# A change to a kernel

A Trainium2 kernel in raw Bass. Each change is traced through the code before it is run; then its result is given, and at the end why.

## The inputs

From the reference program:

~~~python
D_MODEL = 1024
BATCH = 1
SEQ = 256
DEPTH = 1
CHUNK = 64
HEAD_DIM = 64
N_RWKV_HEADS = 8
N_FOX_HEADS = 8
D_RWKV = N_RWKV_HEADS * HEAD_DIM
D_FOX = N_FOX_HEADS * HEAD_DIM
D_MIX = D_RWKV + D_FOX
DECAY_LORA = 64
AAA_LORA = 64
GATE_LORA = 128
R_OFF = 0
K_OFF = D_RWKV
V_OFF = 2 * D_RWKV
WD_OFF = 3 * D_RWKV
AD_OFF = WD_OFF + DECAY_LORA
GD_OFF = AD_OFF + AAA_LORA
RWKV_COLS = GD_OFF + GATE_LORA
FOX_COLS = 4 * D_FOX + N_FOX_HEADS
D_IN = RWKV_COLS + FOX_COLS
Q_BLOCK = 128
N_EXPERTS = 32
TOP_K = 4
D_EXPERT = D_MODEL
SWIGLU_ALPHA = 1.702
SWIGLU_LIMIT = 7.0
EXPERT_BLOCK = 256
NORM_EPS = 1e-6
GN_EPS = 64e-5
N_MOD = 6
kernel_name = 'hybrid_rwkv7_fox_moe_adaln_block'
_drawn_inputs = setup_inputs
def setup_inputs(seed: int = 0):
    key = jax.random.key(seed)
    ks = jax.random.split(key, 32)
    f32 = jnp.float32
    L = DEPTH
    nrm = lambda k, shape, s: jax.random.normal(k, shape, f32) * s
    gain = lambda k, shape: 1.0 + 0.05 * jax.random.normal(k, shape, f32)
    return {
        'x': nrm(ks[0], (BATCH, SEQ, D_MODEL), 1.0),
        'c': nrm(ks[1], (BATCH, D_MODEL), 1.0),
        'w_ada': nrm(ks[2], (L, D_MODEL, N_MOD * D_MODEL), D_MODEL ** -0.5),
        'b_ada': nrm(ks[3], (L, N_MOD * D_MODEL), 0.02),
        'norm1_g': gain(ks[4], (L, D_MODEL)),
        'w_in': nrm(ks[5], (L, D_MODEL, D_IN), D_MODEL ** -0.5),
        'mu_shift': jax.random.uniform(ks[6], (L, RWKV_COLS), f32),
        'w0': jax.random.uniform(ks[7], (L, D_RWKV), f32, -6.0, -1.0),
        'w2': nrm(ks[8], (L, DECAY_LORA, D_RWKV), 0.5 * DECAY_LORA ** -0.5),
        'a0': nrm(ks[9], (L, D_RWKV), 0.5),
        'a2': nrm(ks[10], (L, AAA_LORA, D_RWKV), AAA_LORA ** -0.5),
        'g2': nrm(ks[11], (L, GATE_LORA, D_RWKV), GATE_LORA ** -0.5),
        'k_k': 0.85 + nrm(ks[12], (L, D_RWKV), 0.05),
        'k_a': gain(ks[13], (L, D_RWKV)),
        'r_k': nrm(ks[14], (L, N_RWKV_HEADS, HEAD_DIM), 0.1),
        'gn_w': gain(ks[15], (L, D_RWKV)),
        'gn_b': nrm(ks[16], (L, D_RWKV), 0.02),
        'b_f': jax.random.uniform(ks[17], (L, N_FOX_HEADS), f32, 1.0, 5.0),
        'q_norm_g': gain(ks[18], (L, HEAD_DIM)),
        'k_norm_g': gain(ks[19], (L, HEAD_DIM)),
        'o_norm_g': gain(ks[20], (L, HEAD_DIM)),
        'w_out': nrm(ks[21], (L, D_MIX, D_MODEL), D_MIX ** -0.5),
        'norm2_g': gain(ks[22], (L, D_MODEL)),
        'w_router': nrm(ks[23], (L, D_MODEL, N_EXPERTS), D_MODEL ** -0.5),
        'b_router': nrm(ks[24], (L, N_EXPERTS), 0.01),
        'w_gate_up': nrm(ks[25], (L, N_EXPERTS, D_MODEL, 2 * D_EXPERT), D_MODEL ** -0.5),
        'b_gate_up': nrm(ks[26], (L, N_EXPERTS, 2 * D_EXPERT), 0.02),
        'w_down': nrm(ks[27], (L, N_EXPERTS, D_EXPERT, D_MODEL), D_EXPERT ** -0.5),
        'b_down': nrm(ks[28], (L, N_EXPERTS, D_MODEL), 0.02),
        'final_g': gain(ks[29], (D_MODEL,)),
    }
def setup_inputs(seed=0):
    import zlib
    import numpy as np
    out = dict(_drawn_inputs(seed))
    spreads = {}
    factors = {'gn_w': 2.972,
     'gn_b': 4.077,
     'q_norm_g': 4.365,
     'k_norm_g': 4.3,
     'b_router': 3.106,
     'b_gate_up': 6.822,
     'b_down': 8.0}
    for name, (base, spread) in spreads.items():
        noise = np.random.default_rng([zlib.crc32(name.encode()), seed]).standard_normal(out[name].shape)
        drawn = base * np.exp(spread * noise) if base else spread * noise
        out[name] = jnp.asarray(drawn.astype(out[name].dtype))
    for name, factor in factors.items():
        out[name] = (out[name] * factor).astype(out[name].dtype)
    return out
~~~

## The kernel

This version passes the check below. Parts that the changes do not touch are left out, as marked.

~~~python
import concourse.bass as bass
from concourse import mybir
from contextlib import ExitStack
F32 = mybir.dt.float32
F32R = mybir.dt.float32r
I32 = mybir.dt.int32
I8 = mybir.dt.int8
U32 = mybir.dt.uint32
ALU = mybir.AluOpType
ACT = mybir.ActivationFunctionType
AX = mybir.AxisListType
P = 128
D = 1024
KT = D // P
T = 256
TT = T // P
HD = 64
NH = 8
NF = NH * HD // P
NC = 512
# ... lines 21 to 23 left out
NE = 32
TOPK = 4
CT = 4
CAP = P // CT
NQ = D // CT
MAXB = T // CAP
KSTEPS = 5
NI = NE + T * TOPK // CAP
# ... lines 32 to 35 left out
NOUT = D // NC
# ... lines 37 to 40 left out
STEPS = 2 * (len(LEVELS) - 1)
SRING = 3
WO_BANK = (4, 7, 2, 3)
RING_ORDER = (1, 3, 4, 5, 2, 0)
ORDER = (12, 13, 14, 15, 4, 5, 6, 7, 0, 1, 2, 3, 8, 9, 10, 11, 16, 17, 18, 19, 20, 21, 22, 23, 28, 29, 30, 24, 25, 26, 27)
NORM_EPS = 1e-6
# ... lines 47 to 57 left out
def build(nc, x, c, w_ada, b_ada, norm1_g, w_in, mu_shift, w0, w2, a0, a2, g2, k_k, k_a, r_k, gn_w,
          gn_b, b_f, q_norm_g, k_norm_g, o_norm_g, w_out, norm2_g, w_router, b_router, w_gate_up,
          b_gate_up, w_down, b_down, final_g, out, dbg=None):
    ctx = ExitStack()
    with ctx:
        sems = {}
        def S(name):
            if name not in sems:
                sems[name] = ctx.enter_context(nc.semaphore(name))
            return sems[name]
# ... lines 68 to 81 left out
        ident = both("ident", [P, P])
        items = both("items", [1, NI + 3], I32)
        n_items = both("n_items", [1, 2], I32)
        last_item = both("last_item", [1, NE], I32)
        first_item = both("first_item", [1, NE + 1], I32)
        pos = both("pos", [P, TT, NE])
        gates = both("gates", [P, TT, NE])
        slots = both("slots", [P, CAP])
        base = both.at
# ... lines 91 to 93 left out
        aT = moe("aT", [P, 4, 2, CAP])
# ... lines 95 to 97 left out
        onehot = moe("onehot", [P, TT, CAP])
        gatehot = moe("gatehot", [P, TT, CT, CAP])
        scat = moe("scat", [P, T])
# ... lines 101 to 103 left out
        bias_i = moe("bias_i", [P, 4, 4])
        assert moe.at <= base + 25 * SLOT
        def at_slot(n, name, shape, dt=F32, off=0):
            return place(name, shape, dt, base + n * SLOT + off)[0]
# ... lines 108 to 165 left out
        ones = tail("ones", [P, P])
# ... lines 167 to 199 left out
        x1 = at_slot(4, "x1", [P, TT, D])
        gate1 = at_slot(6, "gate1", [P, D])
        shift2 = at_slot(7, "shift2", [P, D])
        scale2 = at_slot(8, "scale2", [P, D])
        n2g = at_slot(9, "n2g", [P, D])
        h2 = at_slot(10, "h2", [P, TT, D])
# ... lines 206 to 212 stand in the diff
        top8 = rt("top8", [P, TT, 8])
        idx8 = rt("idx8", [P, TT, 8], U32)
        idxf = rt("idxf", [P, TT, 8])
        texp = rt("texp", [P, TT, TOPK])
        tsum = rt("tsum", [P, TT])
        gk = rt("gk", [P, TT, TOPK, NE])
        sel = rt("sel", [P, TT, NE])
        cnt = rt("cnt", [P, NE])
        ge = rt("ge", [P, MAXB, NE])
# ... lines 222 to 235 stand in the diff
        x1q = at_slot(22, "x1q", [P, D])
        yo = at_slot(4, "yo", [P, TT, D])
        yq = at_slot(6, "yq", [P, D])
        ss3 = at_slot(7, "ss3", [P, 2])
        rs3 = at_slot(7, "rs3", [P, 2], off=64)
        mod_d = nc.dram_tensor("mod_rows", [4 * D], F32, kind="Internal").ap()
        x1_d = nc.dram_tensor("x1_rows", [T, D], F32, kind="Internal").ap()
        bank = [ctx.enter_context(nc.psum_tensor(f"bank{i}", [P, NC], F32)) for i in range(8)]
# ... lines 244 to 294 left out
        def _(sp):
            sp.dma_start(x_sb[:, :, :], x[0].rearrange("(t p) n -> p t n", p=P)).then_inc(S("x_in"), 16)
            for n, (kind, j) in enumerate(stream):
# ... lines 298 to 302 left out
                w = min(NC, src.shape[1] - j * NC)
                sp.dma_start(raw[:, slot_of(n), :, 0:w], wview(src)[:, :, j * NC:j * NC + w])\
# ... lines 305 to 307 left out
            for cc in range(EC):
                sp.wait_ge(*ring_free[RING_ORDER[cc // 2]])
                if cc < KT:
                    load_gu(sp, 0, cc, 0)
# ... lines 312 to 318 stand in the diff
            sp.wait_ge(S("items_ready"), 5)
            with sp.Fori(0, NE // 2 - 1) as q:
                for p in range(2):
                    e = 2 * q + 1 + p
                    before = sp.value_load(last_item[0:1, bass.ds(e - 1, 1)], min_val=0, max_val=NI)
# ... lines 324 to 339 left out
            sp.dma_start(gate2, mod_d[3 * D:4 * D].partition_broadcast(P)).then_inc(S("end_in"), 16)
# ... lines 341 to 345 left out
        def _(pool):
            made = [0]
            def step(ins):
                made[0] += 1
                ins.then_inc(S("pool_step"), 1)
                pool.wait_ge(S("pool_step"), made[0])
            g = nc.gpsimd
            def keep(t, pattern, base_, mult, op=ALU.is_ge, fill=0.0):
                step(g.affine_select(out=t, in_=t, compare_op=op, fill=fill, base=base_,
                                     pattern=pattern, channel_multiplier=mult))
# ... lines 356 to 358 left out
            g.memset(ones[:, :], 1.0).then_inc(S("consts"), 1)
# ... lines 360 to 367 left out
            for half in range(2):
                rows = slice(half * HD, half * HD + HD)
# ... lines 370 to 373 left out
            g.tensor_tensor(center[:, :], center[:, :], ident[:, :], ALU.add).then_inc(S("consts"), 1)
            step(g.memset(lev[:, :, :], 0))
            step(g.memset(levT[:, :, :], 0))
            for n, m in enumerate(LEVELS):
                nb = P // (2 * m)
                for t, half, lo_, hi_ in ((lev, 0, m, 2 * m - 1), (levT, 1, 0, m - 1)):
                    v = t[:, n, :].rearrange("p (b w) -> p b w", w=2 * m)[:, :, half * m:half * m + m]
                    step(g.memset(v, 1))
                    keep(v, [[-2 * m, nb], [0, m]], -lo_, 1)
                    keep(v, [[2 * m, nb], [0, m]], hi_, -1)
            for half in range(2):
# ... lines 385 to 391 stand in the diff
                g.tensor_copy(t[:, :, :], identd[:, :].unsqueeze(1).to_broadcast([P, NU, BLK])).then_inc(S("T_ident"), 1)
            pool.wait_ge(S("y_mm"), 3)
            pool.wait_ge(S("mod_out"), 16)
            pool.dma_start(x1[:, :, :], x[0].rearrange("(t p) n -> p t n", p=P)).then_inc(S("late_in"), 16)
            for n, t in enumerate((gate1, shift2, scale2)):
                pool.dma_start(t[:, :], mod_d[n * D:(n + 1) * D].partition_broadcast(P))\
# ... lines 398 to 404 stand in the diff
            step(g.memset(stri[:, :], 1.0))
# ... lines 406 to 412 stand in the diff
            pool.wait_ge(S("x1_out"), 16)
            def weigh(i):
                e_i = pool.value_load(items[0:1, bass.ds(i + 1, 1)], min_val=0, max_val=NE - 1)
                pool.wait_ge(S("onehot_ready"), i + 1)
                if not isinstance(i, int):
                    pool.wait_ge(S("st_mm"), i)
                for t in range(TT):
                    ins = g.tensor_tensor(gatehot[:, t, :, :], onehot[:, t, :].unsqueeze(1).to_broadcast([P, CT, CAP]),
                                          gates[:, t, bass.ds(e_i, 1)].unsqueeze(2).to_broadcast([P, CT, CAP]),
                                          ALU.mult)
                ins.then_inc(S("gatehot_ready"), 1)
            pool.wait_ge(S("items_ready"), 5)
            n_it = pool.value_load(n_items[0:1, 0:1], min_val=0, max_val=NI - NE) + NE
            pool.wait_ge(S("moe_free"), 1)
# ... lines 427 to 430 left out
        def _(act_e):
# ... lines 432 to 454 left out
            for t in range(TT):
                a.activation(xsq[:, t, :], x_sb[:, t, :], ACT.Square, accum_out=ss[:, t:t + 1])\
                 .then_inc(S("ss_ready"), 1)
            act_e.wait_ge(S("ms_ready"), 1)
            a.activation(rs[:, :], ss[:, :], ACT.Sqrt).then_inc(S("rms_ready"), 1)
# ... lines 460 to 462 left out
            a.activation(first4[:, :], bank[4][:, :], ACT.Copy).then_inc(S("quarters_ready"), 1)
# ... lines 464 to 491 left out
            def root(t, cols, k):
                act_e.wait_ge(S("hms"), k)
                a.activation(t[:, 0:cols], t[:, 0:cols], ACT.Sqrt).then_inc(S("hrms"), 1)
# ... lines 495 to 523 left out
            def take_tm(n):
# ... lines 525 to 527 left out
                a.activation(dst, bank[b][:, :], ACT.Copy).then_inc(S("tm_ev"), 1)
# ... lines 529 to 537 left out
            for cc in range(TT):
                act_e.wait_ge(S("mv_mm"), cc + 1)
                a.activation(MV[:, cc, :], bank[2 + cc][:, :], ACT.Copy).then_inc(S("mv_ev"), 1)
            take_tile(23)
            root(qkinv, 2 * T, 2)
            def take_x(s):
# ... lines 544 to 546 left out
                rows = slice(0, P) if s < STEPS - 2 else slice(HD, P)
                a.activation(XT_[rows, s % 2, :], bank[4][rows, :], ACT.Copy).then_inc(S("x_ev"), 1)
# ... lines 549 to 560 left out
            def soften(h):
                act_e.wait_ge(S("smax"), h + 1)
                for t in range(TT):
                    cols = slice(0, P) if t == 0 else slice(P, 3 * P)
# ... lines 565 to 567 left out
            def take_prT(h):
# ... lines 569 to 571 left out
                a.activation(prT[:, h % 2, :], bank[5][:, 0:3 * P], ACT.Copy).then_inc(S("prT_ready"), 1)
# ... lines 573 to 579 left out
            a.activation(last8[:, :], bank[3][:, :], ACT.Copy).then_inc(S("quarters_ready"), 1)
            take_prT(3)
            for n, (dst, b) in enumerate(((TMV[:, 0, :], 4), (TMV[:, 1, :], 6), (TA[:, :], 7))):
                act_e.wait_ge(S("tx_mm"), n + 1)
                a.activation(dst, bank[b][:, :], ACT.Copy).then_inc(S("tx_ev"), 1)
# ... lines 585 to 590 left out
            a.activation(mrows[:, :], bank[3][0:NROWS, :], ACT.Copy).then_inc(S("mrows_ready"), 1)
            act_e.wait_ge(S("mrows_ready"), 1)
            act_e.dma_start(mod_d.rearrange("(r n) -> r n", n=NC), mrows[:, :]).then_inc(S("mod_out"), 16)
# ... lines 594 to 597 left out
            for t in range(2):
                act_e.wait_ge(S("y_mm"), 2 + t)
                a.activation(yT[:, 2 * t:2 * t + 2, :], bank[(7, 4)[t]][:, :].rearrange("p (m t) -> p m t", m=2),
                             ACT.Copy).then_inc(S("yT_ready"), 1)
# ... lines 602 to 606 left out
            for m in range(NF):
                act_e.wait_ge(S("sums_mm"), 13)
                i = a.activation(yT[:, m, :], bank[(7, 4)[m // 2]][:, (m % 2) * T:(m % 2) * T + T], ACT.Copy,
# ... lines 610 to 612 left out
            for t in range(2):
                a.activation(osq[:, 2 * t:2 * t + 2, :], bank[2 + t][:, :].rearrange("p (m t) -> p m t", m=2),
                             ACT.Square).then_inc(S("osq"), 1)
# ... lines 616 to 636 stand in the diff
                    act_e.wait_ge(S("scattered"), i + 1)
                a.activation(evy[:, :], bank[1][:, 0:NQ], ACT.Copy).then_inc(S("y_ev"), 1)
            def take_gu(i):
# ... lines 640 to 642 left out
                a.activation(evg[:, :], bank[0][:, :], ACT.Copy).then_inc(S("gu_ev"), 1)
            def take_xg(i):
                act_e.wait_ge(S("xg_mm"), i + 1)
                a.activation(xg[:, :], bank[3][:, 0:NQ], ACT.Copy).then_inc(S("xg_ready"), 1)
# ... lines 647 to 650 left out
            def take_scat(i):
                act_e.wait_ge(S("st_mm"), i + 1)
                act_e.wait_ge(S("scattered"), i + 1)
                a.activation(scat[:, :], bank[3][:, T:2 * T], ACT.Copy).then_inc(S("scat_ready"), 1)
# ... lines 655 to 657 left out
            def item(i):
                take_gu(i)
                take_xg(i + 1)
# ... lines 661 to 673 stand in the diff
                take_y(i - 1)
                item(i)
            take_y(n_it - 1)
            for t in range(TT):
                act_e.wait_ge(S("xo_ready"), t + 1)
                if t:
# ... lines 680 to 686 stand in the diff
            v = nc.vector
            made = [0]
            def step(ins):
                made[0] += 1
                ins.then_inc(S("dve_step"), 1)
                dve.wait_ge(S("dve_step"), made[0])
            def ts(out_, in_, s1, s2, op0, op1=None):
                return v.tensor_scalar(out_, in_, s1, s2, op0, op1) if op1 is not None \
                    else v.tensor_scalar(out_, in_, s1, None, op0)
            def stt(out_, in0, s, in1, op0, op1):
                return v.scalar_tensor_tensor(out=out_, in0=in0, scalar=s, in1=in1, op0=op0, op1=op1)
# ... lines 698 to 703 left out
            dve.wait_ge(S("ss_ready"), TT)
            ts(ss[:, :], ss[:, :], 1.0 / D, NORM_EPS, ALU.mult, ALU.add).then_inc(S("ms_ready"), 1)
            dve.wait_ge(S("rms_ready"), 1)
            step(v.reciprocal(rs[:, :], rs[:, :]))
            for t in range(TT):
                ts(x_sb[:, t, :], x_sb[:, t, :], rs[:, t:t + 1], None, ALU.mult).then_inc(S("xn_ready"), 1)
            dve.wait_ge(S("csig"), 1)
            dve.wait_ge(S("consts"), 2)
            tt(csw[:, :, CAP - 1], csil[:, :], colof('c', 0, 8), ALU.mult).then_inc(S("csw_ready"), 1)
            v.tensor_reduce(sumsel[:, :], ident[:, :].rearrange("p (q c) -> p c q", q=CT)[:, 0:NROWS, :], AX.X,
                            ALU.add).then_inc(S("csw_ready"), 1)
            dve.wait_ge(S("csw_ready"), 2)
            v.tensor_copy(hback[:, :].rearrange("p (h c) -> p h c", h=2),
                          sumsel[:, 0:2].unsqueeze(2).to_broadcast([P, 2, HD])).then_inc(S("hback_ready"), 1)
# ... lines 718 to 777 left out
            ts(kinv[:, :], bank[2][:, 0:T], 1e-24, None, ALU.max).then_inc(S("hms"), 1)
# ... lines 779 to 823 left out
            for g in range(2):
# ... lines 825 to 828 left out
                for half in range(2):
                    rows = slice(half * HD, half * HD + HD)
# ... lines 831 to 872 left out
            def weigh(h):
# ... lines 874 to 884 left out
                ts(rmax[:, h % 2, :], rmax[:, h % 2, :], -1.0, None, ALU.mult).then_inc(S("smax"), 1)
# ... lines 886 to 914 left out
            ts(yinv[:, :], bank[6][:, 0:T], 1.0 / HD, GN_EPS, ALU.mult, ALU.add).then_inc(S("hms"), 1)
            step(tt(yT[:, :, :], yT[:, :, :], g_f[:, :, :], ALU.mult))
            dve.wait_ge(S("sums_mm"), 15)
            ts(oinv[:, :], bank[5][:, 0:T], 1.0 / HD, NORM_EPS, ALU.mult, ALU.add).then_inc(S("hms"), 1)
# ... lines 919 to 928 left out
            tt(mix_r[:, :, :], yT[:, :, :], bonus[:, :, :], ALU.add).then_inc(S("mixr_ready"), 1)
            dve.wait_ge(S("sums_mm"), 19)
            for t in range(2):
                i = tt(mix_f[:, t::2, :], mix_f[:, t::2, :], pairs_of((1, 5)[t]), ALU.mult)
# ... lines 933 to 960 stand in the diff
            for t in range(TT):
                i = v.max(top8[:, t, :], logits[:, t, :])
            step(i)
# ... lines 964 to 1009 stand in the diff
                    self.i, self.at = i, {}
                def step(self, name, ins):
                    self.at[name] = len(self.at) + 1
                    ins.then_inc(S("item_step"), 1)
                def wait(self, name):
                    dve.wait_ge(S("item_step"), self.i * K + self.at[name])
            def select(i):
                e_i = dve.value_load(items[0:1, bass.ds(i + 1, 1)], min_val=0, max_val=NE - 1)
                for t in range(TT):
                    ins = ts(onehot[:, t, :], slots[:, :], pos[:, t, bass.ds(e_i, 1)], None, ALU.is_equal)
                ins.then_inc(S("onehot_ready"), 1)
            def pick_tokens(i, body):
                body.step("slots", ts(slots[:, :], slots[:, :], float(CAP), None, ALU.add))
                body.wait("slots")
# ... lines 1024 to 1031 left out
            def join(i, body):
# ... lines 1033 to 1036 left out
                tt(ups[:, :, :, :], turned[:, :, 2:4, :],
                   bias_i[:, :, 2:4].unsqueeze(3).to_broadcast([P, 4, 2, CAP]), ALU.add).then_inc(S("tr_ev"), 1)
            def act(i, body):
                body.wait("gate")
                ts(gated[:, :, :, :], gated[:, :, :, :], LIMIT, None, ALU.min).then_inc(S("gate_ready"), 1)
                dve.wait_ge(S("tr_ev"), i + 2)
# ... lines 1043 to 1048 left out
                tt(aT[:, :, :, :], sig[:, :, :, :], ups[:, :, :, :], ALU.mult).then_inc(S("aT_ready"), 1)
            def item(i):
                body = Body(i)
                pick_tokens(i, body)
                pick_bias(i, body)
# ... lines 1054 to 1060 stand in the diff
                item(i)
            dve.wait_ge(S("end_in"), 16 * 3)
            dve.wait_ge(S("scattered"), n_it + 1)
            for t in range(TT):
                for half in range(NOUT):
                    cols = slice(half * NC, (half + 1) * NC)
                    i = tt(yo[:, t, cols], bank[4 + 2 * t + half][:, :], gate2[:, cols], ALU.mult)
                step(i)
# ... lines 1069 to 1075 stand in the diff
        @block.tensor
        def _(pe):
            mm, tr = nc.tensor.matmul, nc.tensor.transpose
            pe.wait_ge(S("consts"), 1)
            pe.wait_ge(S("rows_in"), 16 * NROWDMA)
            tr(bank[5][:, 0:NROW], rowv[:, :], ident[0:NROW, 0:NROW]).then_inc(S("rowsT"), 1)
# ... lines 1082 to 1125 left out
            def back_heads(src, at, banks, before):
                for half in range(2):
                    for t in range(2):
                        m = 2 * half + t
                        rows = slice(m * CAP, (m + 1) * CAP)
# ... lines 1131 to 1139 left out
            for q in range(6):
                if q >= 3:
                    pe.wait_ge(S("lora_ev"), q - 2)
                for t in range(2):
                    m = 2 * (q % 2) + t
                    o = bank[5 + q % 3][:, t * T:(t + 1) * T]
                    cols = slice(m * P, (m + 1) * P)
# ... lines 1147 to 1215 left out
            for g in range(2):
                for n in range(GU8):
                    for half in range(2):
                        rows = slice(half * HD, half * HD + HD)
# ... lines 1220 to 1226 left out
            def level_x(s):
# ... lines 1228 to 1231 left out
                for n in range(GU8):
                    u = GU8 * g + n
                    for half in range(2):
                        rows = slice(half * HD, half * HD + HD)
# ... lines 1236 to 1242 left out
            def level_t(s):
# ... lines 1244 to 1246 left out
                for n in range(GU8):
                    u = GU8 * g + n
                    at = slice(n * BLK, (n + 1) * BLK)
                    if whole:
                        for half in range(2):
                            rows = slice(half * HD, half * HD + HD)
                            mm(bank[6][rows, at], TdT[rows, u, :], XT_[rows, s % 2, at], start=True, stop=True)
                        for half in range(2):
                            rows = slice(half * HD, half * HD + HD)
# ... lines 1256 to 1287 left out
            def scores(h):
                m, rows = tile_of(h)
# ... lines 1290 to 1306 left out
            def attend(h):
                m, rows = tile_of(h)
# ... lines 1309 to 1315 left out
            def apply_t(n):
                cc, rhs, b = ((0, MV[:, 0, :], 4), (1, MV[:, 1, :], 6), (1, A0t[:, :], 7))[n]
                for h in range(NH):
                    cols = slice(h * HD, (h + 1) * HD)
# ... lines 1320 to 1322 left out
            def apply_rest(n):
                cc, rhs, b = ((0, MV[:, 0, :], 4), (1, MV[:, 1, :], 6), (1, A0t[:, :], 7))[n]
                pe.wait_ge(S("tx_half"), n + 1)
                for h in range(NH):
                    cols = slice(h * HD, (h + 1) * HD)
                    i = mm(bank[b][HD:P, cols], TdT[HD:P, cc * NH + h, :], rhs[HD:P, cols], start=False, stop=h == NH - 1)
                i.then_inc(S("tx_mm"), 1)
            def outputs(u, last_):
                cc, h = u // NH, u % NH
                m, rows = tile_of(h)
# ... lines 1333 to 1357 left out
            mm(bank[3][0:NROWS, :], ident[0:NROWS, 0:NROWS], brows[:, :], start=False, stop=True).then_inc(S("mod_mm"), 1)
            turn_probs(4)
            pe.wait_ge(S("tx_ev"), 1)
            for h in range(NH):
                m, rows = tile_of(h)
# ... lines 1363 to 1368 left out
            for h in range(NH):
                m, rows = tile_of(h)
# ... lines 1371 to 1387 left out
            for u in range(NH, NU):
                m, rows = tile_of(u % NH)
# ... lines 1390 to 1403 left out
            head_sums(osq, 5)
            pe.wait_ge(S("inv_ready"), 3)
            back_heads(yinv, 0, (6, 0), 15)
# ... lines 1407 to 1413 stand in the diff
                    i = mm(bank[WO_BANK[n]][:, :], src, raw[:, slot_of(where[('out', j)]), 4 * part + k, :],
                           start=part == 0 and k == 0, stop=part == 1 and k == 3)
                return i
            pe.wait_ge(S("mixr_ready"), 1)
            for n in range(4):
                if n == 2:
                    pe.wait_ge(S("mixf_ready"), 1)
# ... lines 1421 to 1461 stand in the diff
                    pe.wait_ge(S("xT_ready"), i)
                    pe.wait_ge(S("scat_ready"), i)
                for t in range(TT):
                    for j in range(CT):
                        g = mm(bank[3][j * CAP:(j + 1) * CAP, 0:NQ], onehot[:, t, :],
                               h2[:, t, j * NQ:(j + 1) * NQ], start=t == 0, stop=t == TT - 1)
                g.then_inc(S("xg_mm"), 1)
            def turn_tokens(i):
                pe.wait_ge(S("xg_ready"), i + 1)
                for b in range(NQ // P):
                    g = tr(bank[3][:, b * P:(b + 1) * P], xg[:, b * P:(b + 1) * P], ident[:, :])
                g.then_inc(S("xT_mm"), 1)
# ... lines 1474 to 1480 left out
            def gate_up(i, u, p, q):
                pe.wait_ge(S(f"gu_loaded{u}_{p}"), 16 * (q + 1))
                if u == 0:
                    pe.wait_ge(S("xT_ready"), i + 1)
                    pe.wait_ge(S("gu_ev"), i + 1)
# ... lines 1486 to 1489 left out
            def down(i, e):
                pe.wait_ge(S("aT_ready"), i + 2)
                pe.wait_ge(S("y_ev"), i + 2)
# ... lines 1493 to 1500 left out
            def turn(i):
                pe.wait_ge(S("gu_ev"), i + 2)
                pe.wait_ge(S("tr_ev"), i + 1)
# ... lines 1504 to 1506 left out
            def scatter(i):
                pe.wait_ge(S("y_ev"), i + 3)
                pe.wait_ge(S("scat_ready"), i + 2)
# ... lines 1510 to 1513 left out
            def scatter_part(part, last_):
                for j in range(CT):
                    t = (j + part) % TT
                    rows = slice(j * CAP, (j + 1) * CAP)
# ... lines 1518 to 1528 stand in the diff
                    e, first = 2 * q + p, after
                    after = pe.value_load(first_item[0:1, bass.ds(e + 1, 1)], min_val=0, max_val=NI)
                    with pe.Fori(first, after) as i:
                        gate_up(i, 0, p, q)
                        before = pe.value_load(items[0:1, bass.ds(i, 1)], min_val=0, max_val=NE - 1)
# ... lines 1534 to 1565 left out
~~~

## The check

Each version is built for the chip and then run in the instruction-level simulator with its race detector on. The run must end, and the outputs must be finite and agree with the reference within bounds. A version can fail by a data race, a semaphore race, a deadlock, NaN or inf, wrong values, a read of memory that it has not written, or a refusal by the build. The simulator fills memory that was never written with NaN and refuses most reads of bytes that still belong to an earlier tile.

## Change 1, to the kernel above

~~~diff
--- before.py
+++ after.py
@@ -206,7 +206,7 @@
         h2T = at_slot(12, "h2T", [P, KT, T])
         bgu = at_slot(14, "bgu", [NE, 2 * D])
         wr = at_slot(0, "wr", [P, KT, NE])
-        bdn = at_slot(1, "bdn", [NE, D])
+        bdn = at_slot(1, "bdn", [P, D])
         rt = Region(base + 2 * SLOT)
         brt = rt("brt", [P, NE])
         logits = rt("logits", [P, TT, NE])
@@ -222,14 +222,15 @@
         nblk = rt("nblk", [P, NE])
         binc = rt("binc", [P, NE])
         bexc = rt("bexc", [P, NE])
-        gT = rt("gT", [NE, T])
+        gT = rt("gT", [P, T])
         stri = rt("stri", [P, P])
         iota_e = rt("iota_e", [P, NE])
-        iota_i = rt("iota_i", [1, NI + 3])
-        icmp = at_slot(19, "icmp", [1, NI + 3, NE])
+        iota_p = rt("iota_p", [P, 1])
+        icmp = rt("icmp", [P, NE])
+        least = rt("least", [P, MAXB])
         biasT = at_slot(16, "biasT", [P, NE, 4, 4])
         xtmp = at_slot(19, "xtmp", [P, TT, NC])
-        isum = rt("isum", [1, NI + 3])
+        isum = rt("isum", [P, 1])
         ss2 = rt("ss2", [P, 2])
         rs2 = rt("rs2", [P, 2])
         assert rt.at <= base + 4 * SLOT
@@ -312,7 +313,7 @@
                 else:
                     load_dn(sp, 0, cc - KT)
             free = {17: (S("wo_mm"), 4), 6: (S("h2_ready"), TT), 8: (S("h2_ready"), TT), 14: (S("bias_T"), 1),
-                    12: (S("router_mm"), 1), 4: (S("x1_out"), 16), 0: (S("init_mm"), 1), 2: (S("moe_free"), 1)}
+                    12: (S("router_mm"), 1), 4: (S("x1_out"), 16), 0: (S("init_mm"), 1), 2: (S("items_ready"), 5)}
             for u, n in enumerate(ODD):
                 sp.wait_ge(*free[n])
                 load_gu(sp, 1, u, 1)
@@ -385,7 +386,7 @@
                 rows = slice(half * HD, half * HD + HD)
                 step(g.tensor_copy(levd[rows, :, :], lev[rows, 0:len(LEVELS) - 1, rows]))
                 step(g.tensor_copy(levdT[rows, :, :], levT[rows, 0:len(LEVELS) - 1, rows]))
-            g.iota(slots[:, :], pattern=[[1, CAP]], base=0, channel_multiplier=0,
+            g.iota(slots[:, :], pattern=[[1, CAP]], base=1, channel_multiplier=0,
                    allow_small_or_imprecise_dtypes=True).then_inc(S("consts"), 1)
             g.memset(LR[:, :, :, :], 0.0).then_inc(S("LR_zero"), 1)
             for t in (Td, TdT):
@@ -398,7 +399,8 @@
                     .then_inc(S("late_in"), 16)
             pool.dma_start(n2g[:, :], norm2_g[0].partition_broadcast(P)).then_inc(S("late_in"), 16)
             pool.dma_start(wr[:, :, :], wview(w_router[0])).then_inc(S("late2_in"), 16)
-            pool.dma_start(bdn[:, :], b_down[0]).then_inc(S("late2_in"), 16)
+            for q in range(CT):
+                pool.dma_start(bdn[q * NE:(q + 1) * NE, :], b_down[0]).then_inc(S("late2_in"), 16)
             pool.dma_start(brt[:, :], b_router[0].partition_broadcast(P)).then_inc(S("late2_in"), 16)
             pool.wait_ge(S("mixf_ready"), 1)
             pool.dma_start(bgu[:, :], b_gate_up[0]).then_inc(S("late2_in"), 16)
@@ -406,7 +408,10 @@
             keep(stri[:, :], [[1, P]], -1, -1)
             g.iota(iota_e[:, :], pattern=[[1, NE]], base=0, channel_multiplier=0,
                    allow_small_or_imprecise_dtypes=True).then_inc(S("late_consts"), 1)
-            g.iota(iota_i[:, :], pattern=[[1, NI + 3]], base=-1, channel_multiplier=0,
+            step(g.iota(least[:, :], pattern=[[CAP, MAXB]], base=0, channel_multiplier=0,
+                        allow_small_or_imprecise_dtypes=True))
+            g.memset(least[:, 0:1], -1.0).then_inc(S("late_consts"), 1)
+            g.iota(iota_p[:, :], pattern=[[0, 1]], base=-1, channel_multiplier=1,
                    allow_small_or_imprecise_dtypes=True).then_inc(S("late_consts"), 1)
             pool.wait_ge(S("x1_ready"), 4)
             pool.dma_start(x1_d.rearrange("(t p) n -> p t n", p=P), x1[:, :, :]).then_inc(S("x1_out"), 16)
@@ -616,21 +621,26 @@
             root(yinv, T, 3)
             root(oinv, T, 4)
             for t in range(TT):
-                act_e.wait_ge(S("x1_ready"), 3 + t)
+                act_e.wait_ge(S("x1_ready"), 2 * t + 2)
                 if t:
                     act_e.wait_ge(S("ss_ready"), TT + t)
                 a.activation(x1q[:, :], x1[:, t, :], ACT.Square, accum_out=ss2[:, t:t + 1])\
                  .then_inc(S("ss_ready"), 1)
-            act_e.wait_ge(S("ms_ready"), 2)
-            a.activation(rs2[:, :], ss2[:, :], ACT.Sqrt).then_inc(S("rms_ready"), 1)
-            for n in range(4):
-                act_e.wait_ge(S("h2_T"), n + 1)
-                a.activation(h2T[:, 2 * n:2 * n + 2, :], bank[2 + n][:, :].rearrange("p (k t) -> p k t", k=2),
+                act_e.wait_ge(S("ms_ready"), 2 + t)
+                a.activation(rs2[:, t:t + 1], ss2[:, t:t + 1], ACT.Sqrt).then_inc(S("rms_ready"), 1)
+                if t == 0:
+                    for n in range(2):
+                        act_e.wait_ge(S("h2_T"), n + 1)
+                        a.activation(h2T[:, 4 * n:4 * n + 4, 0:P], bank[n][:, :].rearrange("p (k t) -> p k t", k=4),
+                                     ACT.Copy).then_inc(S("h2T_ready"), 1)
+            for n in range(2):
+                act_e.wait_ge(S("h2_T"), n + 3)
+                a.activation(h2T[:, 4 * n:4 * n + 4, P:T], bank[2 + n][:, :].rearrange("p (k t) -> p k t", k=4),
                              ACT.Copy).then_inc(S("h2T_ready"), 1)
             act_e.wait_ge(S("tdiff"), 1)
             a.activation(texp[:, :, :], texp[:, :, :], ACT.Exp).then_inc(S("texp_ready"), 1)
             act_e.wait_ge(S("gT_mm"), 1)
-            a.activation(gT[:, :], bank[3][0:NE, 0:T], ACT.Copy).then_inc(S("gT_ready"), 1)
+            a.activation(gT[:, :], bank[3][:, 0:T], ACT.Copy).then_inc(S("gT_ready"), 1)
             def take_y(i):
                 act_e.wait_ge(S("dn_mm"), 4 * (i + 1) + 4)
                 if not isinstance(i, int) or i >= 0:
@@ -661,13 +671,13 @@
                 take_xT(i + 1)
                 take_scat(i)
                 sigmoid(i)
-            act_e.wait_ge(S("items_ready"), 5)
-            n_it = act_e.value_load(n_items[0:1, 0:1], min_val=0, max_val=NI - NE) + NE
             act_e.wait_ge(S("moe_free"), 1)
-            act_e.wait_ge(S("init_mm"), 1)
             act_e.wait_ge(S("x1_out"), 16)
             take_xg(0)
             take_xT(0)
+            act_e.wait_ge(S("init_mm"), 1)
+            act_e.wait_ge(S("items_ready"), 5)
+            n_it = act_e.value_load(n_items[0:1, 0:1], min_val=0, max_val=NI - NE) + NE
             take_y(-1)
             item(0)
             with act_e.Fori(1, n_it) as i:
@@ -680,7 +690,7 @@
                     act_e.wait_ge(S("ss_ready"), 2 * TT + t)
                 a.activation(yq[:, :], yo[:, t, :], ACT.Square, accum_out=ss3[:, t:t + 1])\
                  .then_inc(S("ss_ready"), 1)
-            act_e.wait_ge(S("ms_ready"), 3)
+            act_e.wait_ge(S("ms_ready"), 4)
             a.activation(rs3[:, :], ss3[:, :], ACT.Sqrt).then_inc(S("rms_ready"), 1)
         @block.vector
         def _(dve):
@@ -933,28 +943,38 @@
             i.then_inc(S("mixf_ready"), 1)
             dve.wait_ge(S("late_in"), 16 * 5)
             step(stt(scale2[:, :], scale2[:, :], 1.0, n2g[:, :], ALU.add, ALU.mult))
-            for j in range(NOUT):
-                for t in range(TT):
-                    n = 2 * j + t
-                    cols = slice(j * NC, (j + 1) * NC)
-                    dve.wait_ge(S("wo_mm"), n + 1)
-                    step(tt(xtmp[:, t, :], bank[WO_BANK[n]][:, :], gate1[:, cols], ALU.mult))
-                    tt(x1[:, t, cols], x1[:, t, cols], xtmp[:, t, :], ALU.add).then_inc(S("x1_ready"), 1)
-            dve.wait_ge(S("ss_ready"), 2 * TT)
-            ts(ss2[:, :], ss2[:, :], 1.0 / D, NORM_EPS, ALU.mult, ALU.add).then_inc(S("ms_ready"), 1)
-            dve.wait_ge(S("rms_ready"), 2)
-            step(v.reciprocal(rs2[:, :], rs2[:, :]))
-            for t in range(TT):
-                step(stt(h2[:, t, :], x1[:, t, :], rs2[:, t:t + 1], scale2[:, :], ALU.mult, ALU.mult))
-                tt(h2[:, t, :], h2[:, t, :], shift2[:, :], ALU.add).then_inc(S("h2_ready"), 1)
+            def add_mix(n):
+                t, j = n // 2, n % 2
+                cols = slice(j * NC, (j + 1) * NC)
+                dve.wait_ge(S("wo_mm"), n + 1)
+                step(tt(xtmp[:, j, :], bank[WO_BANK[n]][:, :], gate1[:, cols], ALU.mult))
+                tt(x1[:, t, cols], x1[:, t, cols], xtmp[:, j, :], ALU.add).then_inc(S("x1_ready"), 1)
+            def scale_rows(t):
+                dve.wait_ge(S("x1_ready"), 2 * t + 2)
+                step(tt(h2[:, t, :], x1[:, t, :], scale2[:, :], ALU.mult))
+                dve.wait_ge(S("ss_ready"), TT + 1 + t)
+                ts(ss2[:, t:t + 1], ss2[:, t:t + 1], 1.0 / D, NORM_EPS, ALU.mult, ALU.add).then_inc(S("ms_ready"), 1)
+                dve.wait_ge(S("rms_ready"), 2 + t)
+                step(v.reciprocal(rs2[:, t:t + 1], rs2[:, t:t + 1]))
+            def shift_rows(t):
+                stt(h2[:, t, :], h2[:, t, :], rs2[:, t:t + 1], shift2[:, :], ALU.mult, ALU.add)\
+                    .then_inc(S("h2_ready"), 1)
+            add_mix(0)
+            add_mix(1)
+            scale_rows(0)
+            add_mix(2)
+            shift_rows(0)
+            add_mix(3)
+            scale_rows(1)
+            shift_rows(1)
             dve.wait_ge(S("bias_T"), 1)
             bT = bank[7][:, :].rearrange("p (s e) -> p s e", e=NE)
             for j in range(4):
                 i = ts(biasT[:, :, :, j].rearrange("p e b -> p b e"), bT[:, 4 * j:4 * j + 4, :], float(j // 2),
                        None, ALU.add)
             i.then_inc(S("biasT_ready"), 1)
-            dve.wait_ge(S("late2_in"), 16 * 4)
-            dve.wait_ge(S("late_consts"), 2)
+            dve.wait_ge(S("late2_in"), 16 * 7)
+            dve.wait_ge(S("late_consts"), 3)
             dve.wait_ge(S("router_mm"), 1)
             step(tt(logits[:, :, :], bank[6][:, 0:TT * NE].rearrange("p (t e) -> p t e", t=TT),
                     brt[:, :].unsqueeze(1).to_broadcast([P, TT, NE]), ALU.add))
@@ -964,46 +984,51 @@
             for t in range(TT):
                 i = v.max_index(idx8[:, t, :], top8[:, t, :], logits[:, t, :])
             step(i)
-            v.tensor_copy(idxf[:, :, :], idx8[:, :, :])
+            step(v.tensor_copy(idxf[:, :, :], idx8[:, :, :]))
             tt(texp[:, :, :], top8[:, :, 0:TOPK], top8[:, :, 0:1].to_broadcast([P, TT, TOPK]), ALU.subtract)\
                 .then_inc(S("tdiff"), 1)
+            for t in range(TT):
+                i = tt(gk[:, t, :, :], iota_e[:, :].unsqueeze(1).to_broadcast([P, TOPK, NE]),
+                       idxf[:, t, 0:TOPK].unsqueeze(2).to_broadcast([P, TOPK, NE]), ALU.is_equal)
+            step(i)
+            v.tensor_reduce(sel[:, :, :], gk[:, :, :, :].rearrange("p t k e -> p t e k"), AX.X, ALU.add)\
+                .then_inc(S("sel_ready"), 1)
             dve.wait_ge(S("texp_ready"), 1)
             step(v.tensor_reduce(tsum[:, :], texp[:, :, :], AX.X, ALU.add))
             step(v.reciprocal(tsum[:, :], tsum[:, :]))
             step(tt(texp[:, :, :], texp[:, :, :], tsum[:, :].unsqueeze(2).to_broadcast([P, TT, TOPK]), ALU.mult))
             for t in range(TT):
-                for k in range(TOPK):
-                    i = ts(gk[:, t, k, :], iota_e[:, :], idxf[:, t, k:k + 1], texp[:, t, k:k + 1],
-                           ALU.is_equal, ALU.mult)
+                i = tt(gk[:, t, :, :], gk[:, t, :, :],
+                       texp[:, t, :].unsqueeze(2).to_broadcast([P, TOPK, NE]), ALU.mult)
             step(i)
-            step(v.tensor_reduce(gates[:, :, :], gk[:, :, :, :].rearrange("p t k e -> p t e k"), AX.X, ALU.add))
-            ts(sel[:, :, :], gates[:, :, :], 0.0, None, ALU.is_gt).then_inc(S("sel_ready"), 1)
+            v.tensor_reduce(gates[:, :, :], gk[:, :, :, :].rearrange("p t k e -> p t e k"), AX.X, ALU.add)\
+                .then_inc(S("sel_ready"), 1)
+            v.memset(aT[:, :, :, :], 0.0).then_inc(S("aT_ready"), 1)
+            v.memset(scat[:, :], 0.0).then_inc(S("scat_ready"), 1)
+            v.memset(bias_i[:, :, :], 0.0).then_inc(S("moe_free"), 1)
             dve.wait_ge(S("rank_mm"), 1)
-            step(v.tensor_copy(cnt[:, :], bank[2][:, 2 * NE:3 * NE]))
-            for j in range(MAXB):
-                i = ts(ge[:, j, :], cnt[:, :], float(CAP * j), None, ALU.is_gt if j else ALU.is_ge)
-            step(i)
+            step(tt(ge[:, :, :], bank[2][:, 2 * NE:3 * NE].unsqueeze(1).to_broadcast([P, MAXB, NE]),
+                    least[:, :].unsqueeze(2).to_broadcast([P, MAXB, NE]), ALU.is_gt))
             step(v.tensor_reduce(nblk[:, :], ge[:, :, :].rearrange("p j e -> p e j"), AX.X, ALU.add))
             step(v.tensor_tensor_scan(binc[:, :], ones[:, 0:NE], nblk[:, :], 0.0, ALU.mult, ALU.add))
             step(tt(bexc[:, :], binc[:, :], nblk[:, :], ALU.subtract))
-            step(ts(bexc[:, :], bexc[:, :], float(CAP), None, ALU.mult))
-            step(tt(pos[:, :, :], bank[2][:, 0:TT * NE].rearrange("p (t e) -> p t e", t=TT),
-                    bexc[:, :].unsqueeze(1).to_broadcast([P, TT, NE]), ALU.add))
+            step(stt(pos[:, :, :], bexc[:, :].unsqueeze(1).to_broadcast([P, TT, NE]), float(CAP),
+                     bank[2][:, 0:TT * NE].rearrange("p (t e) -> p t e", t=TT), ALU.mult, ALU.add))
             step(stt(pos[:, :, :], pos[:, :, :], 1.0, sel[:, :, :], ALU.add, ALU.mult))
-            step(ts(pos[:, :, :], pos[:, :, :], -1.0, None, ALU.add))
-            step(tt(icmp[:, :, :], binc[0:1, :].unsqueeze(1).to_broadcast([1, NI + 3, NE]),
-                    iota_i[:, :].unsqueeze(2).to_broadcast([1, NI + 3, NE]), ALU.is_le))
-            step(v.tensor_reduce(isum[:, :], icmp[:, :, :], AX.X, ALU.add))
-            ts(items[:, :], isum[:, :], float(NE - 1), None, ALU.min).then_inc(S("items_ready"), 1)
+            for t in range(TT):
+                i = ts(onehot[:, t, :], slots[:, :], pos[:, t, 0:1], None, ALU.is_equal)
+            i.then_inc(S("onehot_ready"), 1)
+            step(ts(icmp[:, :], binc[:, :], iota_p[:, 0:1], None, ALU.is_le))
+            step(v.tensor_reduce(isum[:, :], icmp[:, :], AX.X, ALU.add))
+            ts(isum[:, :], isum[:, :], float(NE - 1), None, ALU.min).then_inc(S("sel_ready"), 1)
             ts(last_item[:, :], binc[0:1, :], -1.0, None, ALU.add).then_inc(S("items_ready"), 1)
             ts(n_items[:, :], binc[0:1, NE - 1:NE].to_broadcast([1, 2]), float(-NE), None, ALU.add).then_inc(S("items_ready"), 1)
             v.memset(first_item[:, 0:1], 0).then_inc(S("items_ready"), 1)
             v.tensor_copy(first_item[:, 1:NE + 1], binc[0:1, :]).then_inc(S("items_ready"), 1)
+            dve.wait_ge(S("rank_mm"), 2)
+            v.tensor_copy(items[:, :], bank[2][0:1, 3 * P:3 * P + NI + 3]).then_inc(S("items_ready"), 1)
             dve.wait_ge(S("items_ready"), 5)
             dve.wait_ge(S("biasT_ready"), 1)
-            v.memset(aT[:, :, :, :], 0.0).then_inc(S("aT_ready"), 1)
-            v.memset(scat[:, :], 0.0).then_inc(S("scat_ready"), 1)
-            v.memset(bias_i[:, :, :], 0.0).then_inc(S("moe_free"), 1)
             K = KSTEPS
             class Body:
                 def __init__(self, i):
@@ -1054,7 +1079,6 @@
                 join(i, body)
                 act(i, body)
                 assert len(body.at) == K
-            select(0)
             n_it = dve.value_load(n_items[0:1, 0:1], min_val=0, max_val=NI - NE) + NE
             item(0)
             with dve.Fori(1, n_it) as i:
@@ -1069,7 +1093,7 @@
                 tt(yo[:, t, :], yo[:, t, :], x1e[:, t * D:(t + 1) * D], ALU.add).then_inc(S("xo_ready"), 1)
             dve.wait_ge(S("ss_ready"), 3 * TT)
             ts(ss3[:, :], ss3[:, :], 1.0 / D, NORM_EPS, ALU.mult, ALU.add).then_inc(S("ms_ready"), 1)
-            dve.wait_ge(S("rms_ready"), 3)
+            dve.wait_ge(S("rms_ready"), 4)
             step(v.reciprocal(rs3[:, :], rs3[:, :]))
             for t in range(TT):
                 stt(yo[:, t, :], yo[:, t, :], rs3[:, t:t + 1], fg, ALU.mult, ALU.mult).then_inc(S("out_ready"), 1)
@@ -1407,7 +1431,7 @@
             pe.wait_ge(S("inv_ready"), 4)
             back_heads(oinv, 0, (1, 5), 17)
             def mix_out(n, part):
-                j, t = n // 2, n % 2
+                t, j = n // 2, n % 2
                 pe.wait_ge(*loaded(where[('out', j)]))
                 for k in range(4):
                     src = (mix_r, mix_f)[part][:, k, t * P:(t + 1) * P]
@@ -1421,41 +1445,46 @@
                 mix_out(n, 0)
             for n in range(4):
                 mix_out(n, 1).then_inc(S("wo_mm"), 1)
-            pe.wait_ge(S("late2_in"), 16 * 4)
+            pe.wait_ge(S("late2_in"), 16 * 7)
             pe.wait_ge(S("x1_ready"), 2)
             for s in range(16):
                 i = tr(bank[7][:, s * NE:(s + 1) * NE], bgu[:, pairs(s % 4, s // 4 * NC)], ident[0:NE, 0:NE])
             i.then_inc(S("bias_T"), 1)
-            pe.wait_ge(S("h2_ready"), TT)
-            for n in range(4):
-                for k in (2 * n, 2 * n + 1):
-                    for t in range(TT):
-                        i = tr(bank[2 + n][:, (k % 2) * T + t * P:(k % 2) * T + (t + 1) * P],
-                               h2[:, t, k * P:(k + 1) * P], ident[:, :])
-                i.then_inc(S("h2_T"), 1)
-            pe.wait_ge(S("h2T_ready"), 4)
             for t in range(TT):
+                pe.wait_ge(S("h2_ready"), t + 1)
+                for n in range(2):
+                    for k in range(4):
+                        i = tr(bank[2 * t + n][:, k * P:(k + 1) * P], h2[:, t, (4 * n + k) * P:(4 * n + k + 1) * P],
+                               ident[:, :])
+                    i.then_inc(S("h2_T"), 1)
                 for k in range(KT):
+                    if k % 4 == 0:
+                        pe.wait_ge(S("h2T_ready"), 2 * t + k // 4 + 1)
                     i = mm(bank[6][:, t * NE:(t + 1) * NE], h2T[:, k, t * P:(t + 1) * P], wr[:, k, :],
                            start=(k == 0), stop=(k == KT - 1))
             i.then_inc(S("router_mm"), 1)
             pe.wait_ge(S("sel_ready"), 1)
-            pe.wait_ge(S("late_consts"), 2)
+            pe.wait_ge(S("late_consts"), 3)
+            mm(bank[2][:, 2 * NE:3 * NE], ones[:, :], sel[:, 0, :], start=True, stop=False)
+            mm(bank[2][:, 2 * NE:3 * NE], ones[:, :], sel[:, 1, :], start=False, stop=True)
             mm(bank[2][:, 0:NE], stri[:, :], sel[:, 0, :], start=True, stop=True)
             mm(bank[2][:, NE:2 * NE], ones[:, :], sel[:, 0, :], start=True, stop=False)
-            mm(bank[2][:, NE:2 * NE], stri[:, :], sel[:, 1, :], start=False, stop=True)
-            mm(bank[2][:, 2 * NE:3 * NE], ones[:, :], sel[:, 0, :], start=True, stop=False)
-            mm(bank[2][:, 2 * NE:3 * NE], ones[:, :], sel[:, 1, :], start=False, stop=True)\
+            mm(bank[2][:, NE:2 * NE], stri[:, :], sel[:, 1, :], start=False, stop=True)\
                 .then_inc(S("rank_mm"), 1)
+            pe.wait_ge(S("sel_ready"), 2)
             for t in range(TT):
-                i = tr(bank[3][0:NE, t * P:(t + 1) * P], gates[:, t, :], ident[:, :])
+                for q in range(CT):
+                    i = mm(bank[3][q * NE:(q + 1) * NE, t * P:(t + 1) * P], gates[:, t, :], ident[:, :],
+                           start=True, stop=True)
             i.then_inc(S("gT_mm"), 1)
             pe.wait_ge(S("gT_ready"), 1)
             pe.wait_ge(S("biasT_ready"), 1)
             for t in range(TT):
                 for half in range(NOUT):
-                    mm(bank[4 + 2 * t + half][:, :], gT[:, t * P:(t + 1) * P], bdn[:, half * NC:(half + 1) * NC],
-                       start=True, stop=False).then_inc(S(("gu_ev", "y_ev", "tr_ev", "init_mm")[2 * t + half]), 1)
+                    q = 2 * t + half
+                    rows = slice(q * NE, (q + 1) * NE)
+                    mm(bank[4 + q][:, :], gT[rows, t * P:(t + 1) * P], bdn[rows, half * NC:(half + 1) * NC],
+                       start=True, stop=False).then_inc(S(("gu_ev", "y_ev", "tr_ev", "init_mm")[q]), 1)
             def gather(i):
                 pe.wait_ge(S("onehot_ready"), i + 1)
                 if not isinstance(i, int):
@@ -1518,11 +1547,13 @@
                     o = bank[4 + 2 * t + j // 2][:, (j % 2) * NQ:(j % 2 + 1) * NQ]
                     g = mm(o, scat[rows, t * P:(t + 1) * P], evy[rows, :], start=False, stop=last_)
                 return g
+            pe.wait_ge(S("moe_free"), 1)
+            gather(0)
+            pe.wait_ge(S("sel_ready"), 3)
+            mm(bank[2][0:1, 3 * P:4 * P], isum[:, 0:1], ident[:, :], start=True, stop=True).then_inc(S("rank_mm"), 1)
+            turn_tokens(0)
             pe.wait_ge(S("items_ready"), 5)
             n_it = pe.value_load(n_items[0:1, 0:1], min_val=0, max_val=NI - NE) + NE
-            pe.wait_ge(S("moe_free"), 1)
-            gather(0)
-            turn_tokens(0)
             with pe.Fori(0, NE // 2) as q:
                 after = pe.value_load(first_item[0:1, bass.ds(2 * q, 1)], min_val=0, max_val=NI)
                 for p in range(2):
~~~

### Trace

1. Hunks in order.
- Tiles: `bdn`, `gT` grow to 128 partitions. `iota_i` goes; `iota_p`, `icmp`, `least` enter `rt`; `isum` becomes [P,1].
- sp: `free[2]` waits for `items_ready` 5 instead of `moe_free`.
- pool: `slots` starts at 1; four `bdn` DMAs; `least`, `iota_p`; `late_consts` reaches 3.
- ACT: square, root and `h2T` copy per row tile; `gT` copy on 128 partitions; prologue reordered; final `ms_ready` 4.
- DVE: `add_mix`, `scale_rows`, `shift_rows`; new selection, `pos`, item list; `select(0)` becomes inline; memsets move up.
- PE: `mix_out` swaps t and j; transposes use banks 0 to 3; rank order; `gT` by matmul; initial matmuls per row tile; `gather(0)` earlier; `isum` matmul into bank 2.

2. Space. In bytes, `rt` holds 128+256+64+64+64+32+8+1024+256+128+1024+384+1024+512+128+4+128+32+4+8+8 = 5280 before padding. `x1` (8 KiB) occupies slots 4 and 5, so two slots hold 8192. The assertion has room.

3. Mix output order. With `t, j = n // 2, n % 2`, n=0,1 make row tile 0 in banks 4 and 7, and n=2,3 make tile 1 in banks 2 and 3. `add_mix` uses the same formula, so `x1_ready` 2 means tile 0 is whole and 4 means both are. `xtmp[:, j]` is reused two calls later on the same engine, after a stepped instruction. Could a weight be missing for n=1, j=1? Part 0 already visits both j before any part 1 matmul, so both weights must be resident together.

4. Does the swap delay a release? Weight j=0 was last read at n=1 (`wo_mm` 2) and is now last read at n=2 (`wo_mm` 3). sp reloads the ring on `ring_free[RING_ORDER[cc // 2]]`, whose definition is left out. A count of `wo_mm` 2 there would be a race; a count of 4 would not. The printed `free[17]` uses 4. This stays a residual risk.

5. Norm counts. Earlier `ss_ready` is 2, `ms_ready` 1, `rms_ready` 1.
- t=0: the square brings `ss_ready` to 3, DVE waits for `TT + 1 + 0` = 3 and brings `ms_ready` to 2, ACT's root brings `rms_ready` to 2, and DVE waits for 2.
- t=1: 4, 3, 3, with matching waits.
- At the end the squares reach 5 and 6, DVE waits for 6, `ms_ready` becomes 4, and `rms_ready` 4 is awaited.

6. Cycle check around `h2`. ACT blocks on `h2_T` 1 and 2 before its second square. PE supplies these after `h2_ready` 1, which follows `add_mix(2)`, which needs only `wo_mm` 3. PE's `late2_in` and `x1_ready` 2 are met by pool DMAs and `add_mix(1)`. DVE then waits at `scale_rows(1)` for a square ACT reaches after those copies. No cycle forms.

7. `h2` values: x1·scale2 is stepped, then multiplied by `rs2` and added to `shift2`, equal to the old product and sum. `h2` is now written while n=2,3 of the mix may run. Their printed operands are `mix_r`, `mix_f`, `raw`; the places of these are left out, though slot 17 is the one released on `wo_mm` 4, and `h2` is slots 10 and 11.

8. Banks. Tile 0 transposes write banks 0 and 1, whose back-spread values DVE consumed before `mixr_ready` and `mixf_ready`, both awaited by PE. Tile 1 writes banks 2 and 3 after `h2_ready` 2, hence after `add_mix(3)`. `h2T_ready` waits are 1,2 and 3,4, each against its own copy. Bank 6 is read after `router_mm`. The second router group's start clears bits, not the finished first group's data, as the Trainium skill's PSUM page states.

9. Selection. Top four indices against `iota_e` give `sel` of 0 or 1; the later product by `texp` overwrites `gk` after the sum that read it, with steps between. `late_consts` is incremented by `iota_e`, `least[:, 0:1]`, `iota_p`; both consumers wait for 3. `late2_in` counts wr, four bdn, brt, bgu: 7, awaited as `16 * 7`.

10. Positions. `least` is -1,32,64,...,224, so each expert gets at least one block, as the old `is_ge` gave. The `stt` has one PSUM input, which is legal for VectorE. `pos` is 0 for unselected tokens and `bexc`·CAP + rank + 1 otherwise; `slots` begins 1..32. The missing subtraction and the base of 1 cancel. Item 0 is expert 0 because `binc[0]` ≥ 1, so `pos[:, t, 0:1]` replaces the lookup correctly.

11. Item list. Partition r of `isum` counts `binc <= r - 1`, the old formula. Counts come through `ones`, so `binc` is equal on every partition. The matmul against `ident` writes row 0, columns 384 to 511 of bank 2; the copy takes 67. Does it collide with DVE's bank 2 reads? PE waits for `sel_ready` 3, after the stepped `pos` instruction, and DVE reads only after `rank_mm` 2.

12. `gT`. Four M=32 matmuls per t write partitions 0, 32, 64, 96 of bank 3, so the 128-partition ACT copy reads only written data. `bdn` and `gT` rows q·32 meet in K=32 matmuls. The four row tiles could overlap in time, and different row tiles of one tiling mode may not write one bank × quadrant with no order between them; the outputs are `bank[4 + q]`, four banks.

13. Prologue. PE: `moe_free`, `gather(0)` with `onehot_ready` 1, `sel_ready` 3, the `isum` matmul, then `turn_tokens(0)` needing ACT's `xg_ready`. ACT needs `moe_free`, `x1_out`, `xg_mm`, none downstream of `items_ready`. DVE reaches `rank_mm` 2 and completes five `items_ready` increments. ACT still waits for `init_mm` before `take_y(-1)`, so the shared `y_ev` and `gu_ev` keep their order. Memsets of `aT`, `scat`, `bias_i` come after both squares, should `x1q` overlap them.

14. `free[2]`. The slot 2 reload needs `gT`, `isum`, `binc` finished. `items_ready` 5 follows `rank_mm` 2, on a matmul behind the initial ones; matmuls complete in program order on TensorE. DVE's own `rt` reads precede its last increment. `free[0]` still waits for the fourth initial matmul, covering all of `bdn`.

15. Weighing. No certain fault appears in the printed lines. The riskiest new access is the one-row matmul into bank 2 between live readers, closed by `pe.wait_ge(S("sel_ready"), 3)` and `dve.wait_ge(S("rank_mm"), 2)`. The remaining doubt is the unseen ring release against the later read of the j=0 weights, which would be a data race. The forecast is a pass.

Verdict before the run: it passes the check (chance of passing: 75 in 100).

### Result

The version passed the check. It also gave the right result on a Trainium2 chip.

## Why change 1 passed

A near version failed with a data race:

~~~text
RaceCondition: Single-core race (core 0)
WRITE(odd7_206) without proper synchronization with prior op READ(iota_p_186) which is DVE instruction #276, but this WRITE is only synchronized with DVE instructions through #267. The current op is SDMA packets on HWDGE queue of SP (qSPDynamicHW) engines 0,1,2,3,4,5,6,7,8,9,10,11,12,13,14,15 (#42 on engine 0).
[cut]
~~~

From that version to this one:

~~~diff
--- before.py
+++ after.py
@@ -314,5 +314,5 @@
                     load_dn(sp, 0, cc - KT)
             free = {17: (S("wo_mm"), 4), 6: (S("h2_ready"), TT), 8: (S("h2_ready"), TT), 14: (S("bias_T"), 1),
-                    12: (S("router_mm"), 1), 4: (S("x1_out"), 16), 0: (S("init_mm"), 1), 2: (S("moe_free"), 1)}
+                    12: (S("router_mm"), 1), 4: (S("x1_out"), 16), 0: (S("init_mm"), 1), 2: (S("items_ready"), 5)}
             for u, n in enumerate(ODD):
                 sp.wait_ge(*free[n])
~~~

The easiest place to break was the reload of the slot 2 buffer on SP's DMA queue. The change moves `v.memset(bias_i[:, :, :], 0.0).then_inc(S("moe_free"), 1)` ahead of the rank and item work. In the passing kernel it stood after `dve.wait_ge(S("items_ready"), 5)`, so `moe_free` then came after DVE's last access to the `rt` tiles at `base + 2 * SLOT`. After the move it no longer does.

The near version kept `2: (S("moe_free"), 1)`. Its message names the pair: the DMA write of `odd7_206` against the DVE read of `iota_p_186`, #276, with DVE covered only through #267. Nine compute instructions follow the `bias_i` memset up to `step(ts(icmp[:, :], binc[:, :], iota_p[:, 0:1], None, ALU.is_le))`, and 267 + 9 = 276. So #267 is likely that memset.

This version waits for `(S("items_ready"), 5)`. The copy into `items` comes last on DVE, after the stepped instructions that write `icmp` and `isum` and after `dve.wait_ge(S("rank_mm"), 2)`. That count comes from PE's `isum` matmul, issued after the initial matmuls that read `gT`; the Trainium skill's TensorE page has matmuls complete in program order. The rule in this kernel, from message and code, is that a reload must wait for an increment on or after the last access to the old bytes.

The trace in hindsight. Step 14 decided it: "`items_ready` 5 follows `rank_mm` 2", and the DVE reads of `rt` come before the last increment. It did not name `iota_p` or say that `moe_free` had become too early; step 15 ranked the bank 2 matmul as riskier, though the near run broke at the slot 2 reload.

The recount gives 5280 bytes of `rt`, seven `late2_in` DMAs and a 67-element copy.

Step 4 left the `ring_free` doubt open on left-out lines; the pass shows no race there in the simulator. Step 7 rested on unseen placements of `mix_r`, `mix_f` and `raw`, and step 8 partly on left-out DVE reads of the spread banks; no run faulted them.

To carry over. When a semaphore increment is moved earlier on its engine, recheck every wait on it elsewhere, especially a DMA that reuses memory, against the last read of the old tiles there.
